# A change to a kernel

A Trainium2 kernel in raw Bass. Each change is traced through the code before it is run; then its result is given, and at the end why.

## The inputs

From the reference program:

~~~python
D_MODEL = 2048
BATCH = 1
SEQ = 512
DEPTH = 1
DEC_BATCH = 8
DEC_SEQ = 4
PAST_LEN = 4096
PAGE_SIZE = 128
N_META = 16
H_A = 4
DH_A = 128
D_A = H_A * DH_A
H_IDX = 16
D_IDX = 64
TOPK_MAX = 256
N_BUCKETS = 32
MAX_DIST = 128
Q_BLOCK = 128
H_B = 12
P_B = 64
D_B = H_B * P_B
N_B = 128
G_B = 2
CONV_W = 4
CONV_B = D_B + 2 * G_B * N_B
H_C = 6
DK_C = 128
DV_C = 128
D_C = H_C * DV_C
CONV_C = 2 * H_C * DK_C + H_C * DV_C
D_MIX = D_A + D_B + D_C
D_FF = 4 * D_MODEL
CHUNK = 64
EPS = 1e-6
ATTN_SCALE = DH_A ** -0.5
IDX_SCALE = (H_IDX * D_IDX) ** -0.5
SPLIT_SIZES = (D_A, D_A, D_A, H_IDX * D_IDX, D_IDX, H_IDX, D_B, CONV_B, H_B, CONV_C, D_C, H_C, H_C)
N_IN = sum(SPLIT_SIZES)
kernel_name = "hybrid_dsa_ssd_gdn_decode_step"
~~~

The reference program's inputs, by name, type and shape:

~~~text
x_prompt: float32 [1, 512, 2048]
x_sample: float32 [8, 4, 2048]
cache_k: float32 [1, 320, 128, 4, 128]
cache_v: float32 [1, 320, 128, 4, 128]
cache_kidx: float32 [1, 320, 128, 64]
page_table: int32 [8, 32]
state_ssm_conv: float32 [1, 8, 3, 1280]
state_ssm: float32 [1, 8, 12, 64, 128]
state_gdn_conv: float32 [1, 8, 3, 2304]
state_gdn: float32 [1, 8, 6, 128, 128]
meta_tokens: float32 [16, 2048]
rel_bias: float32 [32, 4]
norm_mix: float32 [1, 2048]
w_in: float32 [1, 2048, 7784]
q_norm: float32 [1, 128]
k_norm: float32 [1, 128]
ssm_conv_w: float32 [1, 4, 1280]
ssm_conv_b: float32 [1, 1280]
ssm_dt_bias: float32 [1, 12]
ssm_A_log: float32 [1, 12]
ssm_D: float32 [1, 12]
ssm_norm: float32 [1, 768]
gdn_conv_w: float32 [1, 4, 2304]
gdn_dt_bias: float32 [1, 6]
gdn_A_log: float32 [1, 6]
gdn_norm: float32 [1, 128]
w_out: float32 [1, 2048, 2048]
norm_mlp: float32 [1, 2048]
w_up: float32 [1, 2048, 8192]
w_down: float32 [1, 8192, 2048]
~~~

## The kernel

This version passes the check below. Parts that the changes do not touch are left out, as marked.

~~~python
from collections import namedtuple
from contextlib import ExitStack
import numpy as np
import concourse.bass as bass
from concourse import mybir
F32 = mybir.dt.float32
U32 = mybir.dt.uint32
I32 = mybir.dt.int32
ALU = mybir.AluOpType
ACT = mybir.ActivationFunctionType
AX = mybir.AxisListType
AP = bass.AP
P = 128
D = 2048
KT = D // P
SEQ, META = 512, 16
TP = SEQ + META
DB, DT = 8, 4
TS = DB * DT
TOK = TP + TS
HALF = TOK // 2
NT = [128, 128, 128, 128, TOK - 512]
TAIL = NT[4]
TAILP = TP - 512
HA, DH = 4, 128
DA = HA * DH
HI, DI = 16, 64
HB, PB, NB = 12, 64, 128
DBm = HB * PB
HC, DK = 6, 128
# ... lines 31 to 33 left out
NCONV = (CB + CC) // P
# ... lines 35 to 43 left out
R_QI, R_CONV = 0, 1024
N_Q, N_K, N_V, N_KI, N_WI, N_ZB, N_DT, N_ZC, N_A, N_B = 0, 512, 1024, 1536, 1600, 1616, 2384, 2396, 3164, 3170
NTM = 3176
# ... lines 47 to 83 left out
PARTS = 2
# ... lines 85 to 123 left out
class LoadAndNorm:
    def __init__(self, nc, dram, sb):
        self.nc, self.dram, self.sb = nc, dram, sb
    def enter(self, ctx, stage, ps):
        sem = lambda n: ctx.enter_context(self.nc.semaphore(f"ln_{n}"))
        sbuf = lambda n, s: ctx.enter_context(self.nc.sbuf_tensor(f"ln_{n}", s, F32))
        self.xT, self.first3, self.tile = sbuf("xT", [P, KT, TOK]), sbuf("x_tok", [P, 3, D]), sbuf("tile", [P, 4, TOK])
        self.ss, self.rstd = sbuf("ss", [P, 5]), sbuf("rstd", [P, TOK])
# ... lines 132 to 137 left out
    def x_tok(self, i):
        if i < 3:
            return self.first3[:, i, :]
        flat = (self.stage if i == 3 else self.tile)[:, :, :].rearrange("p a b -> p (a b)")
# ... lines 142 to 155 left out
    def tensor(self, pe):
        ident = self.sb["ident"]
# ... lines 158 to 179 left out
        h, sb = self.sb["h"], self.sb
# ... lines 181 to 197 left out
    def turn_out(self, dve):
        for i in range(5):
            for g in range(4):
                n = 4 * i + g
                dve.wait_ge(self.turned, n + 1)
                src = self.turn_ps[n % 4][:, :].rearrange("p (k t) -> p k t", k=4)[:, :, 0:NT[i]]
# ... lines 204 to 236 left out
class ConvAhead:
    def __init__(self, nc, dram, sb, first_load):
        self.nc, self.dram, self.sb, self.first_load = nc, dram, sb, first_load
    def enter(self, ctx):
        sem = lambda n: ctx.enter_context(self.nc.semaphore(f"ca_{n}"))
        sbuf = lambda n, s: ctx.enter_context(self.nc.sbuf_tensor(f"ca_{n}", s, F32))
        self.x = self.sb["ssc_all"][:, 0:3 * XW].rearrange("p (r w) -> p r w", r=3)
        self.y, self.par, self.state = sbuf("y", [P, 2, YW]), sbuf("par", [P, len(AHEAD), 5]), sbuf("state", [P, len(AHEAD), DB, 3])
        self.par_in, self.zeroed, self.evac, self.laid, self.tapped, self.conv, self.silu = (
            sem(n) for n in ("par_in", "zeroed", "evac", "laid", "tapped", "conv", "silu"))
        self.chain = sem("chain")
# ... lines 248 to 293 left out
    def finish(self, act, a):
# ... lines 295 to 298 left out
        src = AP(tensor=own.tensor, offset=own.offset, ap=[list(own.ap[0]), [7, DB], [1, DT]])
# ... lines 300 to 307 left out
def project_in(nc, dram, sb, plan, tag, banks, side=None, front=None, ahead=None):
    h, ring, raw = sb["h"], sb["w_ring"], sb["w_raw"]
    loads = loads_of(plan)
    N = len(loads)
    with ExitStack() as ctx:
        sem = lambda n: ctx.enter_context(nc.semaphore(f"{tag}_{n}"))
        stage = ctx.enter_context(nc.sbuf_tensor(f"{tag}_stage", [P, 4, CH], F32))
        ps = [ctx.enter_context(nc.psum_tensor(f"{tag}_ps{n}", [P, CH], F32)) for n in range(banks)]
# ... lines 316 to 363 left out
        def _(sp):
            if front:
                front.sync(sp)
            for n, ld in enumerate(loads):
                half = ld.kn // PARTS
                for q in range(PARTS):
                    if n:
                        sp.wait_ge(split[q], n)
                    at = 0
                    for col, width in ld.segs:
                        k0 = ld.k0 + half * q
                        src = dram["w_in"][0, P * k0:P * (k0 + half), col:col + width]
# ... lines 376 to 433 left out
        def _(act):
# ... lines 435 to 451 left out
            for n, ld in enumerate(loads):
                for x in range(outputs(ld)):
                    b, at = first_out[n] + x, staged_until[n] + x
# ... lines 455 to 525 left out
        self.eng, self.sem, self.n = eng, sem, 0
# ... lines 527 to 535 left out
def convolve(nc, dram, consts, sb):
    with ExitStack() as ctx:
        sem = lambda n: ctx.enter_context(nc.semaphore(n))
        sbuf = lambda n, s: ctx.enter_context(nc.sbuf_tensor(n, s, F32))
# ... lines 540 to 547 left out
        small = [ctx.enter_context(nc.psum_tensor(f"conv_small{n}", [P, P], F32)) for n in range(2)]
        l3 = [ctx.enter_context(nc.psum_tensor(f"conv_l3_{n}", [P, 4, P], F32)) for n in range(2)]
        par_in, zeroed = sem("conv_par_in"), sem("conv_zeroed")
        x_in, feat_in = [sem(f"conv_x_in{n}") for n in range(R)], [sem(f"conv_feat_in{n}") for n in range(R)]
        xlast_in, last3_ready = sem("conv_xlast_in"), sem("conv_last3_ready")
        laid, first, conv, act_ready, turned = sem("laid"), sem("first_tap"), sem("conv_done"), sem("silu_ready"), sem("turned")
        small_out, l3_turned, l3_out, saved, chain = (
# ... lines 555 to 558 left out
        before = lambda at: sum(f in nth for f in strips[0:at])
# ... lines 560 to 564 left out
        raw, bias, alog = sbuf("g_raw", [P, 5, 24]), sbuf("g_bias", [P, 18]), sbuf("g_alog", [P, 18])
# ... lines 566 to 569 left out
        ps = ctx.enter_context(nc.psum_tensor("g_ps", [P, 5, 36], F32))
        pe_ps = ctx.enter_context(nc.psum_tensor("g_el", [P, 13, 18], F32))
        g_par_in, cleared, raw_in, g_chain, exp_u, ln_w, exp_b, rate_ready, g_ready, sums, cums, done = (
            sem(f"g_{n}") for n in ("par_in", "cleared", "raw_in", "chain", "exp_u", "ln_w", "exp_b", "rate_ready",
                                    "g_ready", "sums", "cums", "done"))
        za, wr, sq_ready, summed, root = (sem(f"g_{n}") for n in ("za", "wr", "sq_ready", "summed", "root"))
# ... lines 576 to 636 left out
        def _(act):
            def silu(f):
# ... lines 639 to 644 left out
                src = AP(tensor=own.tensor, offset=own.offset, ap=[list(own.ap[0]), [7, DB], [1, DT]])
# ... lines 646 to 766 left out
        def _(pe):
            ident = sb["ident"]
# ... lines 769 to 802 left out
def bc(ap, shape):
    return ap.broadcast_to(shape)
# ... lines 805 to 817 left out
def scans(nc, dram, consts, sb):
    with ExitStack() as ctx:
        sem = lambda n: ctx.enter_context(nc.semaphore(f"sc_{n}"))
        sbuf = lambda n, s: ctx.enter_context(nc.sbuf_tensor(f"sc_{n}", s, F32))
# ... lines 822 to 824 left out
        flat = lambda ps: ps[:, :, :].rearrange("p a b -> p (a b)")
# ... lines 826 to 836 left out
        kT, lT, t, p1, dec, decU = (sbuf(n, [P, HC, P]) for n in ("kT", "lT", "t", "p1", "dec", "decU"))
# ... lines 838 to 861 left out
        def _(pe):
            ident = sb["ident"]
# ... lines 864 to 1074 left out
        def _(dve):
# ... lines 1076 to 1166 left out
            def inverses():
# ... lines 1168 to 1170 left out
                for i in range(5):
# ... lines 1172 to 1202 left out
                    for lev in range(nlev(i)):
                        k = lev0(i) + lev
                        if lev == 0:
                            dve.wait_ge(p["m_ready"], k + 1)
                            eye = sb["ident"][0:n, 0:n].unsqueeze(1)
# ... lines 1208 to 1238 left out
def scans_tail(nc, dram, sb):
    with ExitStack() as ctx:
        sem = lambda n: ctx.enter_context(nc.semaphore(f"tl_{n}"))
        sbuf = lambda n, s: ctx.enter_context(nc.sbuf_tensor(f"tl_{n}", s, F32))
# ... lines 1243 to 1246 left out
        flat = lambda ps: ps[:, :, :].rearrange("p a b -> p (a b)")
# ... lines 1248 to 1259 left out
        st_smp = used(2).rearrange("p (b h e) -> p b h e", b=DB, h=HC)
# ... lines 1261 to 1265 left out
        d_names = ("loaded", "st_ready", "wk_ready", "inter", "r_ready", "y_read", "u_done", "u_out", "o_done", "o_out",
                   "upd", "upd_out", "inT_done", "inT_out", "own_ready", "chain", "s_done")
        d = {name: sem(f"d_{name}") for name in d_names}
        loaded, saved = sem("loaded"), sb["states_saved"]
        t_names = ("b_in", "c_in", "silu", "gated", "norm_c_done", "cleared", "sq_b", "sq_c", "ss_c", "root", "z_free", "z_tail",
                   "chain")
        tg, z_in = {name: sem(f"t_{name}") for name in t_names}, [sem(f"t_z_in{n}") for n in range(2)]
        z_tok, norm_b, norm_c, ss = (sb[name] for name in ("z", "norm_b", "norm_c", "gate_ss"))
        parts = ((0, slice(0, 4)), (1, slice(4, 6)))
        nat = lambda ap: ap.rearrange("(q r) p n -> (r p) q n", r=2)
# ... lines 1276 to 1282 stand in the diff
                sp.dma_start(z_tok[:, i % 2, 0:DBm], dram["projN"][rows, N_ZB:N_ZB + DBm]).then_inc(z_in[i % 2], 16)
                sp.dma_start(z_tok[:, i % 2, DBm:], dram["projN"][rows, N_ZC:N_ZC + DC]).then_inc(z_in[i % 2], 16)
# ... lines 1285 to 1288 left out
            for b in range(DB):
                sp.dma_start(s_nat[:, b], nat(dram["state_ssm"][0, b])).then_inc(loaded, 16)
# ... lines 1291 to 1295 left out
            sp.dma_start(tail[:, 0:DBm], dram["projN"][tok, N_ZB:N_ZB + DBm]).then_inc(tg["z_tail"], 16)
            sp.dma_start(tail[:, DBm:2 * DBm], dram["projN"][tok, N_ZC:N_ZC + DC]).then_inc(tg["z_tail"], 16)
# ... lines 1298 to 1306 left out
        def _(pool):
# ... lines 1308 to 1344 left out
            for z in range(2):
                part = slice(PB * z, PB * (z + 1))
                src = sb["el"][part, 5:13, 0:12].rearrange("p b (q r) -> p q b r", r=2)[:, :, :, z]
# ... lines 1348 to 1363 left out
        def _(pe):
            ident = sb["ident"]
# ... lines 1366 to 1418 left out
            def delta():
# ... lines 1420 to 1449 left out
                pe.wait_ge(d["o_out"], 1)
# ... lines 1451 to 1457 left out
                yield
# ... lines 1459 to 1464 stand in the diff
                yield
                for q in range(24):
                    act.wait_ge(s["turned"], q + 1)
                    b, pair = divmod(2 * q, 6)
                    act.activation(s_smp[:, b, P * pair:P * (pair + 2)], flat(e_ps[2 + q % 2])[:, 0:2 * P], ACT.Copy
# ... lines 1470 to 1473 left out
                for k in range(2):
                    act.activation(s_out[:, 3 * k:3 * k + 3, :], e_ps[2 + k][:, 0:3, :], ACT.Copy).then_inc(s["sT_out"], 1)
# ... lines 1476 to 1633 left out
def gate_and_norm(nc, dram, sb):
    with ExitStack() as ctx:
        sem = lambda n: ctx.enter_context(nc.semaphore(f"gn_{n}"))
        mix, ss, yb, yc = sb["mix"], sb["gate_ss"], sb["y_ssd"], sb["y_gdn"]
        n, z, z_tail, sq = TAIL, sb["z"], sb["tm"][0:TAIL, 0, :], sb["sT"][0:TAIL, :]
        st_smp = sb["tm"][:, 2:4, :].rearrange("p i c -> p (i c)")[:, 0:DB * DBm].rearrange("p (b h e) -> p b h e", b=DB, h=HC)
        ps = [ctx.enter_context(nc.psum_tensor(f"gn_ps{n}", [P, 4, P], F32)) for n in range(8)]
# ... lines 1641 to 1693 left out
        def _(pe):
            for i in range(5):
# ... lines 1696 to 1698 left out
                for g in range(3):
# ... lines 1700 to 1702 left out
                    for x in range(4):
                        f = 4 * g + x
                        src = (yb if f < 6 else yc)[0:m, i, P * (f % 6):P * (f % 6 + 1)]
                        last = pe.transpose(ps[c % 8][:, x, 0:m], src, sb["ident"][0:m, 0:m])
                    last.then_inc(s["turned"], 1)
KB = 12
UNITS = D // P
# ... lines 1710 to 1715 stand in the diff
    due = [next(stream, None) for stream in streams]
    while any(at is not None for at in due):
        who = min((at, n) for n, at in enumerate(due) if at is not None)[1]
# ... lines 1719 to 1729 left out
def attend_and_project(nc, dram, consts, sb):
    with ExitStack() as ctx:
        sem = lambda n: ctx.enter_context(nc.semaphore(f"ao_{n}"))
        sbuf = lambda n, s: ctx.enter_context(nc.sbuf_tensor(f"ao_{n}", s, F32))
        psum = lambda n: ctx.enter_context(nc.psum_tensor(f"ao_{n}", [P, CH], F32))
        att, qz = sbuf("att", [P, 9, TOK]), sbuf("qz", [P, 8, 2, TP])
        qT, kT, kiT = att[:, 0:HA, :], att[:, HA:2 * HA, :], att[:, 2 * HA, :]
        v_tok, wi, toe, causal = sbuf("v_tok", [P, 5, DA]), sbuf("wi", [P, 5, HI]), sbuf("toe", [P, HA, 640]), sbuf("causal", [P, P])
# ... lines 1738 to 1746 stand in the diff
        ring, raw = sbuf("ring", [P, 2, 2, UW]), sbuf("raw", [P, PARTS, UW // PARTS])
# ... lines 1748 to 1754 stand in the diff
                 "h_hi", "lo_even", "lo_odd", "product", "added")
        s = {n: sem(n) for n in names}
# ... lines 1757 to 1759 left out
        rows, keys = [P, P, P, P, TAILP], [P * (i + 1) for i in range(4)] + [TP]
        blocks = lambda i: [(P * b, min(P, keys[i] - P * b)) for b in range(i + 1)]
        relus = lambda i, h: HI * (i - 1) + h
        half_of = lambda q: slice(UW // PARTS * q, UW // PARTS * (q + 1))
        WIDE = TP // 2
        wide = ((0, slice(0, WIDE)), (1, slice(WIDE, TP)))
        order = [(when(0, h) - 2.5, "i", 1, h) for h in range(HI)]
# ... lines 1767 to 1772 left out
        for step in order:
# ... lines 1774 to 1801 left out
        def _(sp):
            new = dram["projN"]
            flat = lambda name: (dram[name].rearrange("a b t h d -> (a b t) (h d)") if len(dram[name].shape) == 5
# ... lines 1805 to 1819 left out
            def first_inputs():
                att_t = dram["attT"].rearrange("p (x t) -> p x t", x=9)
                sp.dma_start(att[:, 2 * HA, :], att_t[:, 2 * HA, :]).then_inc(s["ki_in"], 16)
                sp.dma_start(causal[:, :], consts["c_causal"]).then_inc(s["par_in"], 16)
                sp.dma_start(sel[:, :], consts["c_sel"]).then_inc(s["par_in"], 16)
                heads = dram["projT"][0:HI * DI, 0:TP].rearrange("(k x p) t -> x p k t", x=2, p=DI)
                for x in range(2):
                    sp.dma_start(qz[DI * x:DI * (x + 1), :, x, :], heads[x]).then_inc(s["qi_in"], 16)
            def late_inputs():
                att_t = dram["attT"].rearrange("p (x t) -> p x t", x=9)
                for i in range(5):
                    tok = slice(P * i, P * i + NT[i])
                    sp.dma_start(wi[0:NT[i], i, :], new[tok, N_WI:N_WI + HI]).then_inc(s["wi_in"], 16)
                sp.dma_start(att[:, 0:2 * HA, :], att_t[:, 0:2 * HA, :]).then_inc(s["qk_in"], 16)
                skew = dram["skew"]
                for h in range(HA):
                    src = AP(tensor=skew.tensor, offset=skew[h].offset + 127, ap=[[767, P], [1, 640]])
                    sp.dma_start(toe[:, h, :], src).then_inc(s["toe_in"], 16)
                for i in range(5):
                    tok = slice(P * i, P * i + NT[i])
                    sp.dma_start(v_tok[0:NT[i], i, :], new[tok, N_V:N_V + DA]).then_inc(s["v_in"], 16)
                for hh in range(8):
                    sp.dma_start(wq[META * hh:META * (hh + 1), :], new[512:TP, N_WI + 2 * hh:N_WI + 2 * hh + 2]
                                 ).then_inc(s["wq_in"], 16)
            def inputs():
                yield 80.0
                for dst, tok, c, n in (("v_prompt", slice(0, TP), N_V, DA), ("v_sample", slice(TP, TOK), N_V, DA),
                                       ("kidx_prompt", slice(0, TP), N_KI, DI), ("kidx_sample", slice(TP, TOK), N_KI, DI)):
                    sp.dma_start(flat(dst), new[tok, c:c + n]).then_inc(s["copied"], 16)
            def x_tiles():
                for n in range(UNITS + 4):
                    if n >= 4:
                        yield unit_at(n - 3) + 5
                        sp.wait_ge(s["added"], 2 * (n - 3))
                        sp.dma_start(x_t[:, n - 4, META:], xin[:, n % 4, :]).then_inc(x_out[n % 4], 16)
                    if n < UNITS:
                        yield 13.0 + n if n < 4 else unit_at(n - 3) + 8
                        if n >= 4:
                            sp.wait_ge(x_out[n % 4], 16 * (n // 4))
# ... lines 1859 to 1869 stand in the diff
        @block.tensor
        def _(pe):
            def weights():
                for n in range(UNITS):
                    for k in range(KB):
                        yield unit_at(n) + UNIT / KB * k
                        if k % (KB // PARTS) == 0:
                            pe.wait_ge(hi_ready[k // (KB // PARTS)], n + 1)
                            pe.wait_ge(split[k // (KB // PARTS)], n + 1)
# ... lines 1879 to 1881 left out
                        for a, b in ((0, 0), (0, 1), (1, 0)):
                            w = f32r(ring[:, n % 2, a, P * k:P * (k + 1)])
                            for half in range(2):
                                first, last = k == 0 and a == b == 0, k == KB - 1 and a == 1
                                if first and n >= 2:
                                    pe.wait_ge(s["added"], 2 * (n - 2) + half + 1)
# ... lines 1888 to 2051 left out
        def _(dve):
# ... lines 2053 to 2060 left out
                        dve.tensor_tensor(dst, dst, w_ps[2 * (n % 2) + half][:, 0:HM], ALU.add).then_inc(s["added"], 1)
            def mix_tile(k):
                if k % 2:
                    dve.wait_ge(s["h_hi"], k + 1)
                    dve.tensor_tensor(f32r(mh[:, 1, k, :]), mix[:, k, META:], mh[:, 0, k, :], ALU.subtract
                                      ).then_inc(s["lo_odd"], 1)
# ... lines 2067 to 2117 left out
                dve.tensor_copy(outT[:, :, P * i:P * i + rows[i]], o_ps[:, :, 0:rows[i]]).then_inc(s["o_out"], 1)
# ... lines 2119 to 2176 left out
NROW = TS * HA
# ... lines 2178 to 2202 left out
def sample_scores(nc, dram, consts, sb):
    with ExitStack() as ctx:
        sem = lambda n: ctx.enter_context(nc.semaphore(f"ss_{n}"))
        sbuf = lambda n, s, t=F32: ctx.enter_context(nc.sbuf_tensor(f"ss_{n}", s, t))
        psum = lambda n, s: ctx.enter_context(nc.psum_tensor(f"ss_{n}", s, F32))
        GR, NG = 4, PAST // 512
        pt_i, ptf, offs = sbuf("pt_i", [P, DB * NG], I32), sbuf("ptf", [P, DB * NG]), sbuf("offs", [P, DB * NG], U32)
        raw, laid = sbuf("raw", [P, GR, 2, 4 * DI]), sbuf("laid", [P, 2, 4, 2, DI])
        qs, qbd = sbuf("qs", [P, HI, TS]), sbuf("qbd", [P, 4, 2, HI, DT])
        kn, wi = sbuf("kn", [DT, DB, DI]), sbuf("wi", [TS, HI])
        wt, w = sbuf("wt", [TS, DB, HI, DT]), sbuf("w", [P, 4, 2, TS])
# ... lines 2214 to 2220 stand in the diff
        sc = sb["ssc"]
        units = [(g, p) for g in range(NG) for p in range(4)]
        block = ctx.enter_context(nc.Block())
        @block.sync
        def _(sp):
            for q in range(4):
# ... lines 2227 to 2239 stand in the diff
            table = dram["cache_kidx"][0].rearrange("n (r x) d -> (n r) (x d)", x=4)
            for n, (g, p) in enumerate(units):
                if n >= GR:
                    pool.wait_ge(s["laid"], n - GR + 1)
                for x in range(2):
                    c = (2 * p + x) * NG + g
                    pool.indirect_dma_start(raw[:, n % GR, x, :], None, table,
                                            bass.IndirectOffsetOnAxis(ap=offs[:, c:c + 1], axis=0)
                                            ).then_inc(keys_in[n % GR], 16)
# ... lines 2249 to 2271 stand in the diff
                last = dve.tensor_copy(w[:, :, x, :], t_ps[0][:, :, 0:TS])
            last.then_inc(s["w_ready"], 1)
            dve.wait_ge(s["kn_turned"], 1)
            dve.tensor_copy(knT[:, :, :], t_ps[1][:, :, 0:DT]).then_inc(s["w_ready"], 1)
            def scores_out(g):
                dve.wait_ge(s["summed"], 4 * g + 4)
                seg, at = rows_of(g // 4), 512 * (g % 4)
                dve.tensor_copy(sc[seg, at:at + 512], c_ps[g % 2][seg, :]).then_inc(s["sc_out"], 1)
            for n, (g, p) in enumerate(units):
                dve.wait_ge(s["turned"], n + 1)
                if n >= 2:
                    dve.wait_ge(s["scored"], n - 1)
                dve.tensor_copy(kiT[:, n % 2, :].rearrange("p (q r) -> p q r", r=4),
                                t_ps[n % 2][:, :, :].rearrange("p r q -> p q r")).then_inc(s["kiT_ready"], 1)
                if g and p == 1:
                    scores_out(g - 1)
            scores_out(NG - 1)
# ... lines 2289 to 2294 stand in the diff
        def _(act):
            def lay(n):
                act.wait_ge(keys_in[n % GR], 32 * (n // GR + 1))
                if n >= 2:
# ... lines 2299 to 2304 stand in the diff
                    lay(n + 1)
                act.wait_ge(s["scored"], n + 1)
                if n >= 2:
                    act.wait_ge(s["summed"], n - 1)
                act.activation(relu[:, n % 2, :], s_ps[n % 2][:, :], ACT.Relu).then_inc(s["relu_ready"], 1)
            act.wait_ge(s["scored"], len(units) + 1)
            act.wait_ge(s["summed"], len(units))
            act.activation(relu[:, 0, 0:16], s_ps[0][:, 0:16], ACT.Relu).then_inc(s["relu_ready"], 1)
# ... lines 2313 to 2323 stand in the diff
            last.then_inc(s["kn_turned"], 1)
            pe.wait_ge(s["w_ready"], 2)
            def turn(n):
                pe.wait_ge(s["laid"], n + 1)
                if n >= 2:
                    pe.wait_ge(s["kiT_ready"], n - 1)
                for r in range(4):
                    last = pe.transpose(t_ps[n % 2][:, r, :], laid[:, n % 2, r].rearrange("p x d -> p (x d)"), eye[:, :])
                last.then_inc(s["turned"], 1)
            def score(n, p):
                pe.wait_ge(s["kiT_ready"], n + 1)
                if n >= 2:
                    pe.wait_ge(s["relu_ready"], n - 1)
                pe.matmul(s_ps[n % 2][:, :], qbd[:, p].rearrange("d x h t -> d (x h t)"), kiT[:, n % 2, :],
                          start=True, stop=True).then_inc(s["scored"], 1)
            def add(n, g, p):
                pe.wait_ge(s["relu_ready"], n + 1)
                if g >= 2 and p == 0:
                    pe.wait_ge(s["sc_out"], g - 1)
# ... lines 2343 to 2348 stand in the diff
                score(n, p)
                if n:
# ... lines 2351 to 2354 left out
            for p in range(4):
                last = pe.matmul(s_ps[0][:, DT * p:DT * (p + 1)], qbd[:, p].rearrange("d x h t -> d (x h t)"),
# ... lines 2357 to 2362 left out
            last.then_inc(s["summed"], 1)
class Choose:
    def __init__(self, nc, dram, sb):
        self.nc, self.dram, self.sb = nc, dram, sb
# ... lines 2367 to 2374 left out
        s, sb, gains, ss, ps = self.s, self.sb, self.gains, self.ss, self.ps
        chosen, step = Chain(dve, self.chosen), Chain(dve, s["chain"])
# ... lines 2377 to 2390 left out
                dve.tensor_reduce(ss, self.sq, AX.X, ALU.add).then_inc(s["summed"], 1)
# ... lines 2392 to 2404 left out
        s, sb, dram = self.s, self.sb, self.dram
# ... lines 2406 to 2481 left out
class AttendSample:
    dve_lows = DVE_LOWS
    def __init__(self, nc, dram, consts, sb):
        self.nc, self.dram, self.consts, self.sb = nc, dram, consts, sb
    def enter(self, ctx):
        nc = self.nc
        sbuf = lambda n, s, t=F32: ctx.enter_context(nc.sbuf_tensor(f"as_{n}", s, t))
# ... lines 2489 to 2508 left out
        small, pos_bank, dead_bank, self.o_ps = psum("small"), psum("pos_bank"), psum("dead_bank"), psum("o_bank")
# ... lines 2510 to 2522 left out
        self.qk_in = [ctx.enter_context(nc.semaphore(f"as_qk_in{n}")) for n in range(3)]
        self.s = {n: ctx.enter_context(nc.semaphore(f"as_{n}")) for n in names}
        self.rows_in, self.q_in = self.sb["gathered"][0:RING], self.sb["gathered"][RING + 4:RING + 8]
# ... lines 2526 to 2556 left out
    def sync(self, sp, n):
# ... lines 2558 to 2566 left out
        if 0 <= i < 5:
            flat = lambda name: self.dram[name].rearrange("a b t h d -> (a b t) (h d)")
# ... lines 2569 to 2602 left out
        s, N, sb = self.s, self.N, self.sb
# ... lines 2604 to 2606 left out
        step = Chain(dve, s["chain"])
# ... lines 2608 to 2630 left out
        step(dve.tensor_copy(pos[:, TOPS:], sb["c_toks"][first, T_NEWPOS:T_NEWPOS + DT]))
# ... lines 2632 to 2638 left out
        dve.tensor_copy(self.offs[:, :, :], self.off_ps).then_inc(s["offs_ready"], 1)
# ... lines 2640 to 2691 left out
                dve.tensor_reduce(self.ss[0:NT[i], :], self.sq[0:NT[i], :, :], AX.X, ALU.add).then_inc(s["summed"], 1)
# ... lines 2693 to 2765 left out
    def tensor(self, pe, place):
        s, sb, N, eye = self.s, self.sb, self.N, self.sb["ident"]
# ... lines 2768 to 2792 left out
        for n in self.values(place - AT_VALUES - 2):
# ... lines 2794 to 2797 left out
            at = NROW - HA - HA * j
# ... lines 2799 to 2828 left out
KA = DA // P
PIECE = 1024
OUT_PIECES = D // (2 * P)
UPS = FF // (2 * P)
GJ = 4
# ... lines 2834 to 2843 left out
def raw_slots():
    at = {"11": 2, "12": 0, "21": 1, "22": 3, "sum": 4, "spare": 5}
    out = []
    for _ in range(QUADS):
        out.append(at)
        at = {"11": at["spare"], "12": at["11"], "21": at["sum"], "22": at["21"], "sum": at["12"], "spare": at["22"]}
    return out
def output_and_mlp(nc, dram, sb):
    with ExitStack() as ctx:
# ... lines 2853 to 2877 stand in the diff
        tile2 = lambda t: x[:, t, :].rearrange("p (a t) -> p a t", a=2)
        y_tok = lambda i: flat[:, D * (i % 3):D * (i % 3 + 1)]
# ... lines 2880 to 2885 left out
        def mix_row(a, r):
            return hc[:, r, a, 7, :] if r < 7 else hc[:, 6, a, 6, :]
# ... lines 2888 to 2915 left out
        def _(sp):
# ... lines 2917 to 2925 left out
            def load(q, name):
                mh, kh = int(name[0]) - 1, int(name[1]) - 1
                if q < UPS:
                    src = up[kh][:, :, 2 * P * q + P * mh:2 * P * q + P * (mh + 1)]
                else:
                    g, ip = divmod(q - UPS, IPS)
                    src = down[kh][:, GJ * g:GJ * (g + 1), 4 * P * ip + 2 * P * mh:4 * P * ip + 2 * P * (mh + 1)]
# ... lines 2933 to 2961 left out
            def load_hidden(g, c):
# ... lines 2963 to 2967 left out
                sp.wait_ge(hid_out, 32 * GJ * (g + 1))
# ... lines 2969 to 2978 stand in the diff
                load_out(n)
                if n % 2:
                    part = n // 2 - 1
                    sp.wait_ge(added, 4 * (part + 1))
                    sp.dma_start(x_t[:, 4 * part:4 * part + 4, META:], x[:, 4 * part:4 * part + 4, :]).then_inc(x_saved[part], 16)
            for q in range(QUADS):
                loads(q)
                if q == 0:
                    sp.wait_ge(added, 16)
                    sp.dma_start(x_t[:, 12:16, META:], x[:, 12:16, :]).then_inc(x_saved[3], 16)
                if 2 <= q < UPS + 2:
                    store_hidden(q - 2)
                if q == UPS + 1:
                    sp.wait_ge(x_saved[1], 16)
                    sp.dma_start(x[:, 4:8, :], x_t[:, 4:8, META:]).then_inc(x_back[1], 16)
# ... lines 2994 to 3102 left out
        def _(dve):
# ... lines 3104 to 3107 left out
            def sums(q, which):
                at = {name: raw[:, slot, :] for name, slot in slots[q].items()}
# ... lines 3110 to 3202 left out
            def gather(q, idx):
# ... lines 3204 to 3207 left out
                if q > UPS or idx:
                    dve.wait_ge(gathered, 7 * (q - UPS) + idx)
# ... lines 3210 to 3224 stand in the diff
                add_tile(2 * n)
                low(n + 2)
# ... lines 3227 to 3275 left out
        def _(act):
# ... lines 3277 to 3301 left out
            def copy_out(q, idx):
# ... lines 3303 to 3310 left out
                act.activation(dst, ps[:, bank_of(q, idx), 0:HM], ACT.Copy).then_inc(copied, 1)
# ... lines 3312 to 3314 left out
            def hidden_highs(q):
# ... lines 3316 to 3319 left out
                    act.wait_ge(x_saved[2], 16)
                    act.wait_ge(x_saved[3], 16)
# ... lines 3322 to 3334 stand in the diff
                square(2 * n)
# ... lines 3336 to 3341 left out
            for n in range(piece(0, 2), piece(QUADS, 3)):
                q, idx = divmod(n - OUT_PIECES, 7)
                done_q, done = divmod(n - OUT_PIECES - 3, 7)
                if n == piece(0, 3):
                    act.wait_ge(summed, KT)
                    act.activation(rstd.rearrange("p (a t) -> p a t", a=2), ps[:, 6:8, 0:HM], ACT.Sqrt,
                                   bias=sb["eps"][:, 0:1], scale=1.0 / D).then_inc(rooted, 1)
# ... lines 3349 to 3365 left out
def build(nc, dram, consts):
    with ExitStack() as ctx:
        dram["attT"] = nc.dram_tensor("attT", (P, 9 * TOK), F32).ap()
        dram["convT"] = nc.dram_tensor("convT_scratch", (P, len(AHEAD), TOK), F32).ap()
        dram["hid"] = nc.dram_tensor("hid_scratch", (P, UPS * 14 * HM), F32).ap()
        sbuf = lambda n, s, t=F32: ctx.enter_context(nc.sbuf_tensor(n, s, t))
        sb = {}
        for name, cols in (("ident", P), ("ones", P), ("eps", 1)):
            sb[name] = sbuf(name, [P, cols])
# ... lines 3375 to 3381 stand in the diff
            @block.sync
            def _(sp):
                sp.dma_start(sb["ident"][:, :], consts["c_ident"]).then_inc(const_in, 16)
                sp.dma_start(sb["ones"][:, :], consts["c_ones"]).then_inc(const_in, 16)
# ... lines 3386 to 3390 left out
        with ExitStack() as projection:
            own = lambda n, s, t=F32: projection.enter_context(nc.sbuf_tensor(n, s, t))
            sb["h"], sb["w_ring"] = own("h", [P, 2, KT, TOK]), own("w_ring", [P, 2, 2, CHUNK_W])
# ... lines 3394 to 3396 left out
            own = lambda n, s, t=F32: projection.enter_context(nc.sbuf_tensor(f"sm_{n}", s, t))
            for name, shape in (("ssc_all", [P, SEG + DT]), ("c_rows", [P, R_OWN + NROW]), ("c_toks", [2 * TS, T_NEWPOS + DT]),
# ... lines 3399 to 3403 left out
            sb["ssc"] = sb["ssc_all"][0:2 * TS, :]
            sample_scores(nc, dram, consts, sb)
# ... lines 3406 to 3412 stand in the diff
                                ("eq", [P, 5, 18]), ("ecum", [P, 5, 18]), ("wend", [P, 5, 18]), ("el", [P, 13, 18]),
                                ("ssm_d", [P, 12]), ("upto", [P, 2 * P]), ("same", [P, 2 * P]), ("members", [P, 9]),
                                ("y_ssd", [P, 5, DBm]), ("y_gdn", [P, 5, DC]), ("rn", [P, 5, 12])):
                sb[name] = own(name, shape)
            with ExitStack() as inputs:
                own = lambda n, s: inputs.enter_context(nc.sbuf_tensor(n, s, F32))
                for name, shape in (("tm", [P, 5, TM_COLS]), ("bcT", [P, 4, TOK]), ("sT", [P, DBm]), ("st", [P, HC, P]),
                                    ("kbq_tail", [P, HC, 2, TAIL]), ("atT_tail", [P, HC, TAIL]), ("ttT_tail", [P, HC, TAIL])):
                    sb[name] = own(name, shape)
                convolve(nc, dram, consts, sb)
                scans(nc, dram, consts, sb)
                for name, shape in (("s_nat", [P, DB, 6, NB]), ("z", [P, 2, 2 * DBm]), ("norm_b", [P, DBm]), ("norm_c", [P, DK]),
                                    ("gate_ss", [P, 5, 8])):
                    sb[name] = own(name, shape)
# ... lines 3427 to 3436 stand in the diff
        "state_gdn_conv", "state_gdn", "meta_tokens", "rel_bias", "norm_mix", "w_in", "q_norm", "k_norm",
# ... lines 3438 to 3440 left out
_OUTS = [
    ("y_prompt", (1, SEQ, D)), ("y_sample", (DB, DT, D)),
    ("k_prompt", (1, 1, TP, HA, DH)), ("v_prompt", (1, 1, TP, HA, DH)), ("kidx_prompt", (1, 1, TP, DI)),
    ("k_sample", (1, DB, DT, HA, DH)), ("v_sample", (1, DB, DT, HA, DH)), ("kidx_sample", (1, DB, DT, DI)),
# ... lines 3445 to 3449 left out
def kernel(**inputs):
# ... lines 3451 to 3455 left out
    arrays, dram, consts = {}, {}, {}
    def given(name, a):
        arrays[name] = a
        return nc.dram_tensor(name, a.shape, _mybir.dt.from_np(a.dtype), kind="ExternalInput").ap()
# ... lines 3460 to 3475 left out
        consts[name] = given(name, a)
    for name, shape in _OUTS:
        dram[name] = nc.dram_tensor(f"out_{name}", shape, F32, kind="ExternalOutput").ap()
    dram["projT"] = nc.dram_tensor("projT", (R_CONV + NCONV * P, TOK), F32).ap()
    dram["projN"] = nc.dram_tensor("projN", (TOK, NTM), F32).ap()
    dram["skew"] = nc.dram_tensor("skew", (HA, P * 768), F32).ap()
    dram["q_rows"] = nc.dram_tensor("q_rows", (TS, DA), F32).ap()
    dram["xT"] = nc.dram_tensor("xT_scratch", (P, KT * TOK), F32).ap()
    dram["mixT"] = nc.dram_tensor("mixT_scratch", (P, KT * TOK), F32).ap()
# ... lines 3485 to 3487 left out
~~~

## The check

Each version is built for the chip and then run in the instruction-level simulator with its race detector on. The run must end, and the outputs must be finite and agree with the reference within bounds. A version can fail by a data race, a semaphore race, a deadlock, NaN or inf, wrong values, a read of memory that it has not written, or a refusal by the build. The simulator fills memory that was never written with NaN and refuses most reads of bytes that still belong to an earlier tile. The race detector takes semaphore waits and drains, with what follows from them, as order. Queue order serves between TensorE's matmuls and transposes, except in the row-tile case below; on another engine it does not order a compute instruction's write after an earlier compute instruction's read, whatever the distance. It also counts as data races, when nothing orders them, two engines on one PSUM bank and 32-partition quadrant, reads included; two matmuls from different row tiles of one tiling mode into one bank and quadrant; and two Pool instructions in which different Q7 cores both read or both write the same 16 partitions, the cores being counted from each operand's start partition. A wait on an engine's compute instruction covers its earlier compute instructions. Most reads of SBUF or PSUM bytes last written under another tensor's name are refused, padding included.

## Change 1, to the kernel above

~~~diff
--- before.py
+++ after.py
@@ -1276,7 +1276,7 @@
         block = ctx.enter_context(nc.Block())
         @block.sync
         def _(sp):
-            for b in range(DB):
+            for b in range(0, DB, 2):
                 sp.dma_start(st_smp[:, b], dram["state_gdn"][0, b].rearrange("h k v -> k h v")).then_inc(d["loaded"], 16)
             def load_z(i):
                 rows = slice(P * i, P * (i + 1))
@@ -1459,6 +1459,8 @@
             in_turns(ORDER, ssd(), delta())
         @block.scalar
         def _(act):
+            for b in range(1, DB, 2):
+                act.dma_start(st_smp[:, b], dram["state_gdn"][0, b].rearrange("h k v -> k h v")).then_inc(d["loaded"], 16)
             def ssd():
                 act.wait_ge(s["dif"], 1)
                 act.activation(sdec[:, :, :], sdec[:, :, :], ACT.Exp).then_inc(s["dec_ready"], 1)
@@ -1710,6 +1712,7 @@
 TM = TOK - META
 UW = KB * P
 HM = (TOK - META) // 2
+OUT_AT = 2 * TP + 4 * TM
 def kept_half(h):
     return slice(h * HM, (h + 1) * HM)
 def in_time(*streams):
@@ -1738,9 +1741,9 @@
         qi4, wq, sel, selw = sbuf("qi4", [P, P]), sbuf("wq", [P, 2]), sbuf("sel", [P, META]), sbuf("selw", [P, 2, META])
         mix = sb["mix"]
         reused, relu = mix[:, :, :].rearrange("p k t -> p (k t)"), sbuf("relu", [P, 2, TP])
-        bm, lg = (reused[:, 2 * TP * x:2 * TP * (x + 1)].rearrange("p (x t) -> p x t", x=2) for x in range(2))
-        outT = reused[:, 4 * TP:8 * TP].rearrange("p (h t) -> p h t", h=HA)
-        xin = reused[:, 8 * TP:8 * TP + 4 * TM].rearrange("p (x t) -> p x t", x=4)
+        bm, lg = (reused[:, at:at + 2 * TP].rearrange("p (x t) -> p x t", x=2) for at in (OUT_AT + HA * TOK, 0))
+        outT = sb["out_heads"]
+        xin = reused[:, 2 * TP:2 * TP + 4 * TM].rearrange("p (x t) -> p x t", x=4)
         sc, best = sbuf("sc", [P, 3, TP]), sbuf("best", [P, 2, 8])
         mx, den, pT = sbuf("mx", [P, 2]), sbuf("den", [P, 2]), sbuf("pT", [P, 2, 512])
         mh = sbuf("mh", [P, 2, KB, TM])
@@ -1748,7 +1751,7 @@
         s_ps, t_ps, o_bank = [psum("s0"), psum("s1")], psum("t"), psum("o")
         o_ps = o_bank[:, :].rearrange("p (h d) -> p h d", h=HA)
         w_ps = [psum(f"w{n}") for n in range(4)]
-        names = ("par_in", "wi_in", "v_in", "qi_in", "toe_in", "wq_in", "ki_in", "qk_in", "chain", "copied", "w_scaled",
+        names = ("par_in", "wi_in", "v_in", "qi_in", "toe_in", "wq_in", "ki_in", "qk_in", "chain", "copied", "sample_in", "w_scaled",
                  "qi4_ready", "blank",
                  "relu_out", "acc", "mask_ready", "bm_ready", "lg_ready", "lg_out", "exp_ready", "p_ready", "p_turned",
                  "pT_out", "pv", "o_out", "score", "sums_out",
@@ -1859,11 +1862,11 @@
                         if n == 0:
                             sp.wait_ge(s["lo_even"], KB // 2)
                             sp.wait_ge(s["lo_odd"], KB // 2)
+                            sp.dma_start(outT[:, :, TP:TOK], dram["mixT"].rearrange("p (k t) -> p k t", k=KT)[:, 0:HA, TP:TOK]
+                                         ).then_inc(s["sample_in"], 16)
                         sp.dma_start(xin[:, n % 4, :], x_t[:, n, META:]).then_inc(x_in[n % 4], 16)
             in_time(weights(), inputs(), x_tiles())
-            sp.wait_ge(s["o_out"], 5)
-            for h in range(HA):
-                sp.dma_start(dram["mixT"][:, TOK * h:TOK * h + TP], outT[:, h, :]).then_inc(sb["mix_saved"], 16)
+            sp.wait_ge(s["sample_in"], 16)
             sp.wait_ge(s["copied"], 64)
             for n in range(4):
                 sp.wait_ge(x_out[n], 16 * UNITS // 4)
@@ -2214,7 +2217,7 @@
         kiT, knT, relu = sbuf("kiT", [P, 2, 512]), sbuf("knT", [P, 4, DT]), sbuf("relu", [P, 2, 512])
         t_ps, s_ps = [psum(f"t{n}", [P, 4, P]) for n in range(2)], [psum(f"s{n}", [P, 512]) for n in range(2)]
         c_ps = [psum(f"c{n}", [2 * TS, 512]) for n in range(2)]
-        names = ("par_in", "q_in", "chain", "offs_ready", "laid", "q_ready", "w_turned", "w_ready", "turned", "kiT_ready",
+        names = ("par_in", "q_in", "wi_in", "kn_in", "toks_in", "chain", "offs_ready", "laid", "q_ready", "wt_ready", "w_turned", "w_ready", "turned", "kiT_ready",
                  "scored", "relu_ready", "summed", "sc_out", "kn_turned")
         s = {n: sem(n) for n in names}
         keys_in = sb["gathered"][RING:]
@@ -2227,13 +2230,7 @@
                 sp.dma_start(pt_i[32 * q:32 * (q + 1), :], dram["pages_q"][q].partition_broadcast(32)
                              ).then_inc(s["par_in"], 16)
             sp.dma_start(sb["c_rows"][:, :], consts["c_rows"]).then_inc(s["par_in"], 16)
-            sp.dma_start(sb["c_toks"][:, :], consts["c_toks"]).then_inc(s["par_in"], 16)
-            for x in range(2):
-                src = dram["projT"][0:HI * DI, TP:TOK].rearrange("(h d) t -> d h t", d=DI)
-                sp.dma_start(qs[64 * x:64 * (x + 1), :, :], src).then_inc(s["q_in"], 16)
-            sp.dma_start(kn[:, :, :], dram["projN"][TP:TOK, N_KI:N_KI + DI].rearrange("(b s) d -> s b d", s=DT)
-                         ).then_inc(s["q_in"], 16)
-            sp.dma_start(wi[:, :], dram["projN"][TP:TOK, N_WI:N_WI + HI]).then_inc(s["q_in"], 16)
+            sp.dma_start(sb["c_toks"][:, :], consts["c_toks"]).then_inc(s["toks_in"], 16)
         @block.gpsimd
         def _(pool):
             pool.wait_ge(s["offs_ready"], 1)
@@ -2249,23 +2246,24 @@
         @block.vector
         def _(dve):
             step = Chain(dve, s["chain"])
-            dve.wait_ge(s["par_in"], 96)
+            eye = sb["ident"][0:TS, 0:TS].rearrange("p (b t) -> p b t", b=DB).unsqueeze(2)
+            step(dve.memset(qbd[:, :, :, :, :], 0.0))
+            step(dve.tensor_copy(wt[:, :, :, :], bc(eye, [TS, DB, HI, DT])))
+            dve.wait_ge(s["par_in"], 80)
             step(dve.tensor_copy(ptf[:, :], pt_i[:, :]))
             step(dve.tensor_scalar(ptf[:, :], ptf[:, :], 32.0, sb["c_rows"][:, R_MOD:R_MOD + 1], ALU.mult, ALU.add))
             dve.tensor_copy(offs[:, :], ptf[:, :]).then_inc(s["offs_ready"], 1)
-            step(dve.memset(qbd[:, :, :, :, :], 0.0))
-            dve.wait_ge(s["q_in"], 64)
+            dve.wait_ge(s["wi_in"], 16)
+            step(dve.tensor_scalar(wi[:, :], wi[:, :], float(HI * DI) ** -0.5, None, ALU.mult))
+            for b in range(DB):
+                last = dve.tensor_tensor(wt[:, b], wt[:, b], bc(wi[:, :].unsqueeze(2), [TS, HI, DT]), ALU.mult)
+            last.then_inc(s["wt_ready"], 1)
+            dve.wait_ge(s["q_in"], 32)
             q5 = qs[:, :, :].rearrange("d h (p x t) -> d p x h t", x=2, t=DT)
             for x in range(2):
                 half = slice(64 * x, 64 * (x + 1))
                 for p in range(4):
                     last = dve.tensor_copy(qbd[half, p, x], q5[half, p, x])
-            last.then_inc(s["q_ready"], 1)
-            step(dve.tensor_scalar(wi[:, :], wi[:, :], float(HI * DI) ** -0.5, None, ALU.mult))
-            eye = sb["ident"][0:TS, 0:TS].rearrange("p (b t) -> p b t", b=DB).unsqueeze(2)
-            step(dve.tensor_copy(wt[:, :, :, :], bc(eye, [TS, DB, HI, DT])))
-            for b in range(DB):
-                last = dve.tensor_tensor(wt[:, b], wt[:, b], bc(wi[:, :].unsqueeze(2), [TS, HI, DT]), ALU.mult)
             last.then_inc(s["q_ready"], 1)
             dve.wait_ge(s["w_turned"], 1)
             for x in range(2):
@@ -2289,6 +2287,7 @@
             dve.wait_ge(s["summed"], len(units) + 1)
             seg = rows_of(1)
             dve.memset(sc[rows_of(0), SEG:], TAKEN)
+            dve.wait_ge(s["toks_in"], 16)
             dve.tensor_tensor(sc[seg, SEG:], c_ps[0][seg, 0:DT], sb["c_toks"][seg, T_CAUSAL:T_CAUSAL + DT], ALU.add
                               ).then_inc(s["sc_out"], 1)
         @block.scalar
@@ -2299,6 +2298,12 @@
                     act.wait_ge(s["turned"], n - 1)
                 act.activation(laid[:, n % 2], raw[:, n % GR].rearrange("p x (r d) -> p r x d", r=4), ACT.Copy
                                ).then_inc(s["laid"], 1)
+            act.dma_start(wi[:, :], dram["projN"][TP:TOK, N_WI:N_WI + HI]).then_inc(s["wi_in"], 16)
+            for x in range(2):
+                src = dram["projT"][0:HI * DI, TP:TOK].rearrange("(h d) t -> d h t", d=DI)
+                act.dma_start(qs[64 * x:64 * (x + 1), :, :], src).then_inc(s["q_in"], 16)
+            act.dma_start(kn[:, :, :], dram["projN"][TP:TOK, N_KI:N_KI + DI].rearrange("(b s) d -> s b d", s=DT)
+                          ).then_inc(s["kn_in"], 16)
             lay(0)
             for n in range(len(units)):
                 if n + 1 < len(units):
@@ -2313,11 +2318,12 @@
         @block.tensor
         def _(pe):
             eye = sb["ident"]
-            pe.wait_ge(s["q_ready"], 2)
+            pe.wait_ge(s["wt_ready"], 1)
             for p in range(4):
                 last = pe.transpose(t_ps[0][:, p, 0:TS], wt[:, 2 * p:2 * p + 2].rearrange("j x h t -> j (x h t)"),
                                     eye[0:TS, 0:TS])
             last.then_inc(s["w_turned"], 1)
+            pe.wait_ge(s["kn_in"], 16)
             for p in range(4):
                 last = pe.transpose(t_ps[1][:, p, 0:DT], kn[:, 2 * p:2 * p + 2].rearrange("s x d -> s (x d)"),
                                     eye[0:DT, 0:DT])
@@ -2343,6 +2349,7 @@
                 pe.matmul(c_ps[g % 2][:, :], w[:, p].rearrange("q x t -> q (x t)"), relu[:, n % 2, :], start=(p == 0), stop=(p == 3)
                           ).then_inc(s["summed"], 1)
             turn(0)
+            pe.wait_ge(s["q_ready"], 1)
             for n, (g, p) in enumerate(units):
                 if n + 1 < len(units):
                     turn(n + 1)
@@ -2853,25 +2860,27 @@
         sem = lambda n: ctx.enter_context(nc.semaphore(f"om_{n}"))
         sbuf = lambda n, s: ctx.enter_context(nc.sbuf_tensor(f"om_{n}", s, F32))
         x, hc, ring = sbuf("x", [P, KT, TM]), sbuf("hc", [P, 7, 2, 8, HM]), sbuf("ring", [P, SLOTS, 2, PIECE])
-        raw, small = sbuf("raw", [P, 6, PIECE]), sbuf("small", [P, 5 * HM])
+        handed = sb["mix"][:, :, :].rearrange("p k t -> p (k t)")
+        raw = handed[:, 0:6 * PIECE].rearrange("p (s w) -> p s w", s=6)
+        rstd, small = handed[:, 6 * PIECE:6 * PIECE + TM], sbuf("small", [P, 3 * HM])
         ps = ctx.enter_context(nc.psum_tensor("om_ps", [P, BANKS, CH], F32))
         raw_in = [sem(f"raw_in{n}") for n in range(6)]
         hid_in = [[sem(f"hid_in{b}_{c}") for c in range(7)] for b in range(2)]
         x_in, x_saved, x_back = ([sem(f"{n}{q}") for q in range(4)] for n in ("x_in", "x_saved", "x_back"))
         y_out = [sem(f"y_out{i}") for i in range(5)]
-        (mix_in, mix_hi, mix_lo, hi, lo, tile_done, added, sq_ready, summed, sums_done, rooted, rstd_ready, base, t_made, plain_hi, plain_lo,
+        (mix_hi, mix_lo, hi, lo, tile_done, added, sq_ready, summed, sums_done, rooted, rstd_ready, base, t_made, plain_hi, plain_lo,
          t_hi, prepared, s_done, product, copied, joined, scaled, squared, h_made, h_hi, h_lo, hid_out, gathered, tm_turned, tm_out) = (
-            sem(n) for n in ("mix_in", "mix_hi", "mix_lo", "hi", "lo", "tile_done", "added", "sq_ready", "summed", "sums_done",
+            sem(n) for n in ("mix_hi", "mix_lo", "hi", "lo", "tile_done", "added", "sq_ready", "summed", "sums_done",
                              "rooted", "rstd_ready", "base", "t_made", "plain_hi", "plain_lo", "t_hi", "prepared", "s_done", "product",
                              "copied", "joined", "scaled", "squared", "h_made", "h_hi", "h_lo", "hid_out", "gathered",
                              "tm_turned", "tm_out"))
         f32r = lambda ap: ap.bitcast(F32R)
-        flat = raw[:, :, :].rearrange("p a b -> p (a b)")
-        mix = flat[:, 3 * PIECE:3 * PIECE + KA * TM].rearrange("p (r t) -> p r t", t=HM)
+        flat = handed[:, 0:6 * PIECE]
+        mix = lambda r: sb["out_heads"][:, r // 2, META + HM * (r % 2):META + HM * (r % 2 + 1)]
+        mix_tile = lambda k: sb["out_heads"][:, k, META:].rearrange("p (a t) -> p a t", a=2)
         temp = lambda n: flat[:, 3 * PIECE + 5 * HM * (n % 2):3 * PIECE + 5 * HM * (n % 2 + 1)].rearrange("p (r t) -> p r t", t=HM)
-        square_tile = lambda t: small[:, TM * (t % 2):TM * (t % 2 + 1)]
-        rstd = small[:, 0:TM]
-        p1, u2, p5 = (small[:, TM + HM * n:TM + HM * (n + 1)] for n in range(3))
+        square_tile = lambda t: small[:, 0:TM] if t % 2 else rstd
+        p1, u2, p5 = (small[:, HM * n:HM * (n + 1)] for n in range(3))
         rows = x[:, 4:16, :].rearrange("p k (a t) -> p (k a) t", a=2)
         hs, hsplit, u3 = rows[:, 0:8, :], rows[:, 8:22, :].rearrange("p (a c) t -> p a c t", a=2), rows[:, 22, :]
         hid = dram["hid"].rearrange("p (g c a j t) -> p g c a j t", g=GROUPS, c=7, a=2, j=GJ)
@@ -2969,10 +2978,6 @@
                 sp.dma_start(hc[:, slot, :, GJ * half:GJ * (half + 1), :], hid[:, g, c, :, :, :]).then_inc(hid_in[g % 2][c], 16)
             load_out(0)
             load_out(1)
-            sp.wait_ge(sb["mix_saved"], 16 * HA)
-            mix_t = dram["mixT"].rearrange("p (k t) -> p k t", k=KT)
-            sp.dma_start(flat[:, 3 * PIECE:3 * PIECE + KA * TM].rearrange("p (k t) -> p k t", k=KA), mix_t[:, 0:KA, META:]
-                         ).then_inc(mix_in, 16)
             for part in range(4):
                 sp.dma_start(x[:, 4 * part:4 * part + 4, :], x_t[:, 4 * part:4 * part + 4, META:]).then_inc(x_in[part], 16)
             for n in range(2, OUT_PIECES):
@@ -3210,15 +3215,14 @@
                 if q - UPS in (1, 2, 3) and idx == 0:
                     dve.wait_ge(x_back[ip], 16)
                 dve.tensor_tensor(dst, dst, ps[:, b:b + 2, 0:HM], ALU.add).then_inc(gathered, 1)
-            dve.wait_ge(mix_in, 16)
             for k in range(KA):
                 dve.wait_ge(mix_hi, k + 1)
                 if k < 3:
-                    dve.tensor_tensor(f32r(hc[:, 2 * k:2 * k + 2, 1, 7, :]), mix[:, 2 * k:2 * k + 2, :],
+                    dve.tensor_tensor(f32r(hc[:, 2 * k:2 * k + 2, 1, 7, :]), mix_tile(k),
                                       hc[:, 2 * k:2 * k + 2, 0, 7, :], ALU.subtract).then_inc(mix_lo, 1)
                 else:
-                    dve.tensor_tensor(f32r(mix_row(1, 6)), mix[:, 6, :], mix_row(0, 6), ALU.subtract)
-                    dve.tensor_tensor(f32r(mix_row(1, 7)), mix[:, 7, :], mix_row(0, 7), ALU.subtract).then_inc(mix_lo, 1)
+                    dve.tensor_tensor(f32r(mix_row(1, 6)), mix(6), mix_row(0, 6), ALU.subtract)
+                    dve.tensor_tensor(f32r(mix_row(1, 7)), mix(7), mix_row(0, 7), ALU.subtract).then_inc(mix_lo, 1)
                 if k < 2:
                     low(k)
             for n in range(OUT_PIECES):
@@ -3322,13 +3326,12 @@
                 act.activation(f32r(hsplit[:, 0, 0, :]), hs[:, 0, :], ACT.Copy).then_inc(h_hi, 1)
                 act.activation(f32r(hsplit[:, 0, 1:7, :]), hs[:, 2:8, :], ACT.Copy).then_inc(h_hi, 1)
             high(0)
-            act.wait_ge(mix_in, 16)
             for k in range(KA):
                 if k < 3:
-                    act.activation(f32r(hc[:, 2 * k:2 * k + 2, 0, 7, :]), mix[:, 2 * k:2 * k + 2, :], ACT.Copy).then_inc(mix_hi, 1)
+                    act.activation(f32r(hc[:, 2 * k:2 * k + 2, 0, 7, :]), mix_tile(k), ACT.Copy).then_inc(mix_hi, 1)
                 else:
-                    act.activation(f32r(mix_row(0, 6)), mix[:, 6, :], ACT.Copy)
-                    act.activation(f32r(mix_row(0, 7)), mix[:, 7, :], ACT.Copy).then_inc(mix_hi, 1)
+                    act.activation(f32r(mix_row(0, 6)), mix(6), ACT.Copy)
+                    act.activation(f32r(mix_row(0, 7)), mix(7), ACT.Copy).then_inc(mix_hi, 1)
                 if k == 0:
                     high(1)
             for n in range(OUT_PIECES):
@@ -3375,7 +3378,6 @@
         sb["g_mix"], sb["g_mlp"] = sbuf("g_mix", [P, KT]), sbuf("g_mlp", [P, KT])
         sb["gathered"] = [ctx.enter_context(nc.semaphore(f"gathered{n}")) for n in range(RING + 9)]
         sb["states_saved"] = ctx.enter_context(nc.semaphore("states_saved"))
-        sb["mix_saved"] = ctx.enter_context(nc.semaphore("mix_saved"))
         const_in = sb["const_in"] = ctx.enter_context(nc.semaphore("const_in"))
         sb["n_const"] = 4
         with nc.Block() as block:
@@ -3406,7 +3408,6 @@
             project_in(nc, dram, sb, plan[3:], "pm", 4, side=ChooseThenAttend(nc, dram, consts, sb),
                        ahead=ConvAhead(nc, dram, sb, TOKEN_LOADS))
         clear_semaphores(nc, sb)
-        handed = ctx.enter_context(ExitStack())
         with ExitStack() as mixers:
             own = lambda n, s: mixers.enter_context(nc.sbuf_tensor(n, s, F32))
             for name, shape in (("g", [P, 5, 18]), ("dt", [P, 5, 12]), ("beta", [P, 5, 6]), ("cum", [P, 5, 36]),
@@ -3427,10 +3428,11 @@
                 clear_semaphores(nc, sb)
                 scans_tail(nc, dram, sb)
                 clear_semaphores(nc, sb)
-                sb["mix"] = handed.enter_context(nc.sbuf_tensor("mix", [P, KB, TOK], F32, side="right"))
+                sb["mix"] = ctx.enter_context(nc.sbuf_tensor("mix", [P, KB, TOK], F32, side="right"))
+                sb["out_heads"] = sb["mix"][:, :, :].rearrange("p k t -> p (k t)")[:, OUT_AT:OUT_AT + HA * TOK].rearrange(
+                    "p (h t) -> p h t", h=HA)
                 gate_and_norm(nc, dram, sb)
         attend_and_project(nc, dram, consts, sb)
-        handed.close()
         clear_semaphores(nc, sb)
         output_and_mlp(nc, dram, sb)
 _INS = ["x_prompt", "x_sample", "cache_k", "cache_v", "cache_kidx", "page_table", "state_ssm_conv", "state_ssm",
~~~

### Trace

**Step 1. The hunks in order.**
- scans_tail, sync and scalar: the `st_smp` loads split, even b on SP and odd b on ACT, all on `d["loaded"]`.
- Globals: `OUT_AT = 2 * TP + 4 * TM`.
- attend_and_project: `bm`, `lg`, `outT`, `xin` move inside `mix`; new `sample_in`; a load from `mixT` is added; the `mixT` stores and the `o_out` wait go.
- sample_scores: `par_in` and `q_in` split into `par_in`, `toks_in`, `wi_in`, `q_in`, `kn_in`; `wt_ready` is new; four loads move to ACT; DVE work is reordered.
- output_and_mlp: `raw`, `rstd` and the attention tiles become views of `sb["mix"]`; `small` shrinks; `mix_in` goes.
- build: `mix_saved` and `handed` go; `mix` lives in `ctx`; `out_heads` is a view of it.

**Step 2. scans_tail.** SP takes b = 0, 2, 4, 6 and ACT 1, 3, 5, 7, so the total stays 8 × 16 = 128. ACT issues before its first `act.wait_ge(s["dif"], 1)`, so no wait can hold the loads back. The destinations `st_smp[:, b]` are disjoint. The Trainium skill's DMA page counts ACT as an HWDGE issuer, so plain copies are legal there. Does a waiter use a partial count of `loaded`? The waiting line is left out. With the full 128, which engine issues makes no difference, since only the total counts.

**Step 3. sample_scores counts.** `par_in`: four `pt_i` loads and `c_rows` give 80, and DVE waits 80. `toks_in` reaches 16, waited just before `sb["c_toks"][seg, ...]` is read. `wi_in` 16 is waited before `wi` is scaled. `q_in`: two `qs` loads give 32, waited 32. `kn_in` 16 is waited by PE before the `kn` transposes. Every wait equals its semaphore's full total, so no smaller set of increments meets it.

**Step 4. sample_scores order.** DVE memsets `qbd` under `step`, copies the identity into `wt` under `step`, makes `offs`, scales `wi` under `step`, then does eight multiplies, the last with `wt_ready`. `step` is a Chain whose body is partly left out; the same kind of step already ordered the same pairs. Are PE's reads of `wt` covered? `pe.wait_ge(s["wt_ready"], 1)` stands on the eighth multiply and covers the earlier seven. The `qbd` copies end with one `q_ready`, and PE waits 1 after `turn(0)` and before the first `score`.

**Step 5. Can the new order hang?** ACT issues four DMAs with no wait, then `lay(0)` waits for keys. Pool needs `offs_ready`, which needs only SP's 80. DVE next needs `wi_in` and `q_in`, both already issued by ACT. PE needs `wt_ready`, then `kn_in`; DVE's `w_turned` and `kn_turned` follow from those. `turn(0)` comes after `w_ready` 2, so `t_ps` has been copied out by then. There is no cycle. `ident` is read earlier on DVE, but it was loaded in `build`'s opening block and used in the earlier projection block.

**Step 6. Layout in attend_and_project.** TP = 528, TM = 544, TOK = 560, and `mix` holds 12 × 560 = 6720 floats. `lg` is 0:1056, `xin` 1056:3232, `outT` 3232:5472, `bm` 5472:6528. They are disjoint and in bounds. The last head's sample columns are 5440:5472 and touch nothing else.

**Step 7. Do the moved buffers overwrite `mix` tiles still being read?** `mix_tile` and its fellows turn tile k (560k to 560k + 560) into `mh`. SP waits `lo_even` 6 and `lo_odd` 6 at n = 0, before both the `sample_in` load and the first `xin` load. Each low waits for its high, as `dve.wait_ge(s["h_hi"], k + 1)` shows for odd k, so these two DMAs follow all twelve tiles. `bm` moves from tiles 0–1 to tiles 9–11, the last ones read; `lg` moves to tiles 0–1, `outT` from 3–7 to 5–9. If the first `bm` write waited only for early lows, this would be a race. Its guard is left out. A guard on all the lows covers the new place too, and nothing printed shows a partial one. This stays open as the main risk.

**Step 8. Sample columns.** Formerly `mix_t[:, 0:KA, META:]` of `mixT` fed the output, so columns TP:TOK of heads 0–3 were already in that layout, written by the earlier block. The new load reads [128, 4, 32] from the same view. DVE fills 0:528 of `outT`: rows 4 × 128 + 16. Together they fill all 560 columns. No store to `mixT` remains in this block.

**Step 9. The removed waits.** `o_out` 5, `mix_saved` and `mix_in` go. SP now waits `sample_in` 16 before its block ends, so the DMA has landed. DVE's last `outT` copy precedes the end of its block and `clear_semaphores`. `mix` itself passes from gate_and_norm to this block across such a boundary. The boundary's code is not printed; the clears between blocks need all engines to have finished.

**Step 10. Indices in output_and_mlp.** `mix(r)` is head r // 2, from META + 272·(r % 2). The old row r of `(r t)` was the same head and half. `mix_tile(k)` is [128, 2, 272], matching `hc[:, 2 * k:2 * k + 2, 0, 7, :]`.

**Step 11. Overlap with `raw`.** The old tiles lay at 3072:5248, the new at 3232:5472, both in slots 3 to 5. Slot 3 holds heads 0–1, slot 4 heads 1–3, slot 5 part of head 3, as before. `load_out(0)` and `load_out(1)` were issued before the old unguarded DMA into 3072 and up, so they use slots below 3. Later loads meet the same last readers. `temp(1)` is 4432:5792 and already overlapped head 3.

**Step 12. `rstd` and `small`.** `rstd` is 6144:6688, past slot 5 and inside 6720. Even squares share `rstd` and odd squares share `p1` and `u2`, the old pairing. `small` needs 3 × 272 and has it.

**Step 13. Space in output_and_mlp.** `x` 34816, `hc` 121856, `mix` 26880, `small` 3264; `ident` and `ones` 1024, the two gains 128, `eps` 4. That is 187972 plus 8192 per ring slot. `SLOTS` is left out; with three the sum is 212548 against about 212,800. Against the old version the growth is 26880 − 24576 − 2176 = 128 bytes, which fits with three slots. `mix` is on the right side and outlives `mixers`, as it did under `handed`.

**Step 14. Weighing.** Every printed count, bound and index closes. The riskiest new access is the first `bm` write into tiles 9–11, whose guard is not printed; for the added DMA beside it, `sp.wait_ge(s["lo_even"], KB // 2)` and its `lo_odd` twin close the question. The forecast is a pass, with a data race on `mix` as the likeliest alternative.

Verdict before the run: it passes the check (chance of passing: 70 in 100).

### Result

The version passed the check.

## Why change 1 passed

A near version failed with a data race:

~~~text
RaceCondition: Single-core race (core 0)
WRITE(mix) without proper synchronization with prior op READ(mix) which is Activation instruction #898, but this WRITE is only synchronized with Activation instructions through #890. The current op is SDMA packets on HWDGE queue of SP (qSPDynamicHW) engines 0,1,2,3,4,5,6,7,8,9,10,11,12,13,14,15 (#342 on engine 0).
Prior Instruction I-16494 : ACT Activation out=[dt.float32r@ao_mh_set+3264:[[13056, 128], [1, 544]]] in=[dt.float32@mix_set+3376:[[6720, 128], [1, 544]], 0, 1, 0] func=ActivationFunctionType.Copy  update:S[ao_h_hi]++1
[cut]
~~~

From that version to this one:

~~~diff
--- before.py
+++ after.py
@@ -1842,6 +1842,4 @@
                     tok = slice(P * i, P * i + NT[i])
                     sp.dma_start(v_tok[0:NT[i], i, :], new[tok, N_V:N_V + DA]).then_inc(s["v_in"], 16)
-                sp.dma_start(outT[:, :, TP:TOK], dram["mixT"].rearrange("p (k t) -> p k t", k=KT)[:, 0:HA, TP:TOK]
-                             ).then_inc(s["sample_in"], 16)
                 for hh in range(8):
                     sp.dma_start(wq[META * hh:META * (hh + 1), :], new[512:TP, N_WI + 2 * hh:N_WI + 2 * hh + 2]
@@ -1865,4 +1863,6 @@
                             sp.wait_ge(s["lo_even"], KB // 2)
                             sp.wait_ge(s["lo_odd"], KB // 2)
+                            sp.dma_start(outT[:, :, TP:TOK], dram["mixT"].rearrange("p (k t) -> p k t", k=KT)[:, 0:HA, TP:TOK]
+                                         ).then_inc(s["sample_in"], 16)
                         sp.dma_start(xin[:, n % 4, :], x_t[:, n, META:]).then_inc(x_in[n % 4], 16)
             in_time(weights(), inputs(), x_tiles())
~~~

The easiest place to break is the new load of sample columns into `outT`, which lies inside `mix`, as it did before the change. Head 0's sample columns are 3232 + 528 = 3760 to 3792. Tile 6's high reads `mix` from 3376 to 3920, since the message's offset 3376 is 6 × 560 + 16.

In the near version the load stood in `late_inputs`, ahead of the `wq` loads and with no wait beside it. The message names that pair: an SP-queue DMA writes `mix`, an ACT Copy, #898, reads 544 columns from 3376, and the DMA is ordered only through ACT #890.

This version issues the load at n = 0, after `sp.wait_ge(s["lo_even"], KB // 2)` and its `lo_odd` twin. Six odd lows mean DVE passed `dve.wait_ge(s["h_hi"], k + 1)` for k = 11, so twelve highs are done, #898 among them; six even lows close the remaining reads. The `xin` loads follow the same waits. At the end `sp.wait_ge(s["sample_in"], 16)` makes the data land before the block closes.

The rule comes from the check and the message: a DMA that overwrites bytes another engine reads needs a semaphore wait or a drain, or what follows from them, covering that read. The Trainium skill's DMA page likewise gives completion semaphores as the ordering between DMAs.

The trace in hindsight. The forecast was right. Step 7 decided it: both low counts at six stand before the added load. Recounted: `OUT_AT` 3232, `outT` to 5472, `bm` to 6528, 187972 bytes plus 8192 per ring slot, growth 128; all hold. Step 9's "across such a boundary", with "the clears between blocks", is false as printed: `build` shows no `clear_semaphores` between `gate_and_norm` and `attend_and_project`. Steps resting on left-out lines include 2 (the `loaded` waiter), 4 (Chain), 5 (where `ident`'s load is waited for), 7 (the `bm` guard), 8 (the writer of the sample columns), 9 (the boundary's code), 11 (`load_out` slots and last readers), 13 (`SLOTS`). The pass settles those doubts for the checker on this run; a chip was not run.

To carry over. When a buffer is moved into memory that another engine is still reading, give every DMA into it, small side loads included, a wait whose count covers the last reader of each overlapped tile.
